# A change to a kernel

A Trainium2 kernel in raw Bass. Each change is traced through the code before it is run; then its result is given, and at the end why.

## The inputs

From the reference program:

~~~python
D_MODEL = 1024
BATCH = 1
SEQ = 256
DEPTH = 1
EPS = 1e-6
NEG_INF = -1e30
FORCE_BONUS = 1e4
NSA_HEADS = 8
NSA_KV_GROUPS = 2
NSA_HPG = NSA_HEADS // NSA_KV_GROUPS
NSA_HEAD_DIM = 64
CMP_BLOCK = 32
CMP_STRIDE = 16
CMP_HIDDEN = 128
SEL_BLOCK = 64
SEL_TOPK = 16
N_LOCAL_FORCED = 2
WINDOW = 512
SEL_Q_CHUNK = 64
Q_BLOCK = 128
MLA_HEADS = 8
MLA_Q_LORA = 256
MLA_KV_LORA = 128
MLA_NOPE_DIM = 64
MLA_ROPE_DIM = 32
MLA_V_DIM = 64
ROPE_THETA = 10000.0
PEER_HEADS = 8
PEER_N_KEYS = 128
PEER_N_EXPERTS = PEER_N_KEYS * PEER_N_KEYS
PEER_QUERY_DIM = 256
PEER_TOPK = 16
PEER_TOKEN_CHUNK = 256
NSA_Q_W = NSA_HEADS * NSA_HEAD_DIM
NSA_KV_W = NSA_KV_GROUPS * NSA_HEAD_DIM
NSA_GATE_W = 3 * NSA_HEADS
MLA_OUT_W = MLA_HEADS * MLA_V_DIM
IN_SPLITS = (NSA_Q_W, NSA_KV_W, NSA_KV_W, NSA_KV_W, NSA_KV_W, NSA_KV_W, NSA_KV_W, NSA_GATE_W,
             MLA_Q_LORA, MLA_KV_LORA, MLA_ROPE_DIM, D_MODEL, D_MODEL)
IN_WIDTH = sum(IN_SPLITS)
~~~

The reference program's inputs, by name, type and shape:

~~~text
x: float32 [1, 256, 1024]
positions: int32 [1, 256]
norm1_g: float32 [1, 1024]
w_in: float32 [1, 1024, 3768]
nsa_cmp_pos_k: float32 [1, 32, 64]
nsa_cmp_w1_k: float32 [1, 2048, 128]
nsa_cmp_w2_k: float32 [1, 128, 64]
nsa_cmp_pos_v: float32 [1, 32, 64]
nsa_cmp_w1_v: float32 [1, 2048, 128]
nsa_cmp_w2_v: float32 [1, 128, 64]
mla_q_norm_g: float32 [1, 256]
mla_kv_norm_g: float32 [1, 128]
mla_w_uq: float32 [1, 256, 768]
mla_w_ukv: float32 [1, 128, 1024]
w_branch_nsa: float32 [1, 512, 1024]
w_branch_mla: float32 [1, 512, 1024]
w_out: float32 [1, 1024, 1024]
norm2_g: float32 [1, 1024]
peer_w_query: float32 [1, 1024, 2048]
peer_sub_keys_1: float32 [1, 128, 128]
peer_sub_keys_2: float32 [1, 128, 128]
peer_expert_down: float32 [1, 16384, 1024]
peer_expert_up: float32 [1, 16384, 1024]
norm_f_g: float32 [1024]
~~~

## The kernel

This version passes the check below. Parts that the changes do not touch are left out, as marked.

~~~python
from contextlib import ExitStack
import numpy as np
import concourse.bass as bass
from concourse import mybir
F32 = mybir.dt.float32
U32 = mybir.dt.uint32
I32 = mybir.dt.int32
ALU = mybir.AluOpType
ACT = mybir.ActivationFunctionType
AXX = mybir.AxisListType.X
P = 128
DM = 1024
# ... lines 13 to 16 left out
NH = 8
# ... lines 18 to 20 left out
NK = 128
TOP = 16
EPS = 1e-6
NEG = -1e30
LOWEST = -3e38
GELU_C = 0.044715
GELU_S = float(np.sqrt(2.0 / np.pi))
RING = 8
SLOTS = TOP
STEPS = 2 * NH
LAST = STEPS - 1
DIAGS = SLOTS
LAG = 5
PICKS = 4
ADDED = (1, 3, 5, 7, 9, 11)
HALVED = (13, 14, 15)
WEIGHED = [k for k in range(SLOTS) if k not in ADDED + HALVED]
TAIL = STEPS * SLOTS - SLOTS - LAG
# ... lines 39 to 43 left out
class Steps:
    def __init__(self, eng, sem):
        self.eng, self.sem, self.n, self.turn = eng, sem, 0, 0
    def link(self, ins):
        ins.then_inc(self.sem, 1)
        self.n += 1
        self.eng.wait_ge(self.sem, self.turn + self.n)
    def mark(self, ins):
        ins.then_inc(self.sem, 1)
        self.n += 1
    def wait(self):
        self.eng.wait_ge(self.sem, self.turn + self.n)
def bc(ap, dims):
    return bass.AP(ap.tensor, ap.offset, [list(ap.ap[0])] + [list(d) for d in dims])
def up_place(n):
    if n < TAIL:
        return False, n % RING, n // RING + 1
    i = n - TAIL
    turn, i = i // (2 * RING), i % (2 * RING)
    if i % 2:
        return True, i // 2, STEPS * SLOTS // RING + 1 + turn
    slot = (TAIL + i // 2) % RING
    return False, slot, (TAIL + i // 2) // RING + 1 + turn
def block_program(nc, a, out):
    ctx = ExitStack()
    with ctx:
# ... lines 70 to 80 left out
        pool_bd = sb("pool_bd", 6400)
# ... lines 82 to 87 left out
        io16 = sb("io16", 16)
# ... lines 89 to 116 left out
        S_sb = [in_q(2, 256) for _ in range(2)]
        P_sb = [in_q(2, 256) for _ in range(2)]
        PT_sb = [in_q(512) for _ in range(2)]
        o_nsa = [in_q(512) for _ in range(2)]
# ... lines 121 to 137 left out
        w1 = [in_w(16, P) for _ in range(2)]
        kvc = [in_w(256) for _ in range(2)]
        kk = [[in_w(256) for _ in range(2)] for _ in range(2)]
        blk = [in_w(16, 32) for _ in range(2)]
        mla_tok = in_w(2, MLA_W)
        ropt = [in_w(12, 16) for _ in range(2)]
# ... lines 144 to 151 left out
        ring_up = view(region_w, 4096, RING, 1024)
        at[0] = 0
        def in_b(*dims):
            v = view(pool_bd, at[0], *dims)
            at[0] += int(np.prod(dims))
            return v
        qT = in_b(4, 256)
        keyT = [in_b(256) for _ in range(2)]
        val = [in_b(2, P) for _ in range(2)]
        qnT = in_b(4, 256)
        knT = in_b(4, 256)
        vml = in_b(2, 512)
        peT = in_b(3, 256)
        VBD = in_b(512)
# ... lines 166 to 168 left out
        maskC = sb("maskC", 32)
        blkmask = sb("blkmask", 8)
        PTc = sb("PTc", 256)
        coef = sb("coef", 64)
        sums = sb("sums", 56)
        mxs = sb("mxs", 8)
        assert at[0] <= 6400, at[0]
        at[0] = 0
        q_tok = in_b(256)
        q_T = in_b(256)
        top_v = in_b(2, TOP)
        top_if = in_b(2, TOP)
        scrap = in_b(256)
        cand = in_b(256)
        scrap2 = in_b(256)
        hot = in_b(512)
        ts_v = in_b(TOP)
# ... lines 186 to 192 stand in the diff
        d_stat = in_b(16)
        assert at[0] <= 5376
        top_i = sb("top_i", 32, U32)
        pos_i = sb("pos_i", 16, U32)
        ab_i = sb("ab_i", 32, U32)
        chosen = [sb(f"chosen{b}", TOP, U32) for b in range(PICKS)]
        pos_i32 = sb("pos_i32", 2, I32)
        x_in = [sem(f"x_in{t}") for t in range(2)]
        win_in = [sem(f"win_in{b}") for b in range(2)]
        win_q_in = sem("win_q_in")
        g1_in = sem("g1_in")
        vec_in, mla_w_in, cmp_w_in, g2_in, sk_sem, pos_in = (sem(n) for n in (
            "vec_in", "mla_w_in", "cmp_w_in", "g2_in", "sk_sem", "pos_in"))
        wbn_in, wbm_in, wo_in, wq_in, gf_in = (sem(n) for n in ("wbn_in", "wbm_in", "wo_in", "wq_in", "gf_in"))
        wq01_in = sem("wq01_in")
        kk_in = sem("kk_in")
        id_ready, mask_ready, const_ready = sem("id_ready"), sem("mask_ready"), sem("const_ready")
# ... lines 210 to 231 left out
        mg_mm, mg_cp, wo_mm, h_ready = sem("mg_mm"), sem("mg_cp"), sem("wo_mm"), sem("h_ready")
        ssq2, xt2_mm, xt2_cp, back_mm = sem("ssq2"), sem("xt2_mm"), sem("xt2_cp"), sem("back_mm")
        q_mm, q_cp, qt_mm, qt_cp, key_mm = (sem(n) for n in ("q_mm", "q_cp", "qt_mm", "qt_cp", "key_mm"))
        qd_cp = sem("qd_cp")
        keys_read, top_ready, exp_ready, soft_ready = (sem(n) for n in ("keys_read", "top_ready", "exp_ready", "soft_ready"))
        chosen_ready = sem("chosen_ready")
        dn_in = [sem(f"dn_in{r}") for r in range(RING)]
        up_in = [sem(f"up_in{r}") for r in range(RING)]
        dn_used, up_used = sem("dn_used"), sem("up_used")
        poly_ready, tanh_ready, cof_ready, diag_ready = (sem(n) for n in ("poly_ready", "tanh_ready", "cof_ready", "diag_ready"))
# ... lines 242 to 245 left out
        own_dve, own_act, own_pool = sem("own_dve"), sem("own_act"), sem("own_pool")
        UNITS = [(kind, t, j) for kind in ("sel", "win", "mla") for t in range(2) for j in range(4)]
# ... lines 248 to 269 left out
        def tile_of(s):
            return s // NH
        def expert_bank(s, half):
            return 2 * tile_of(s) + half
# ... lines 274 to 281 left out
        RSTD, GELU_C2, GELU_S1, HALF = 18, 36, 38, 40
        def per_token(what, t):
            return stat[:, what + t:what + t + 1]
        cols = [slice(half * 512, (half + 1) * 512) for half in range(2)]
        def up_row(n, at=slice(0, DM)):
            low, slot, _ = up_place(n)
# ... lines 288 to 293 left out
        def _(sp):
# ... lines 295 to 353 left out
        def _(pool):
# ... lines 355 to 360 left out
            def rstd(dst, src, n):
                own.link(pool.tensor_scalar(out=dst, in0=src, scalar1=1.0 / n, scalar2=EPS, op0=ALU.mult, op1=ALU.add))
# ... lines 363 to 367 left out
            for j in range(16):
                pool.memset(ang[:, 0, j:j + 1], float(np.float32(10000.0) ** np.float32(-2.0 * j / ROPE)))
            own.link(pool.iota(io16[:, :], [[1, 16]], base=0, channel_multiplier=0, allow_small_or_imprecise_dtypes=True))
# ... lines 371 to 407 left out
            own.link(pool.affine_select(out=blkmask[:, :], in_=blkmask[:, :], compare_op=ALU.is_ge, fill=0.0, base=15,
                                        pattern=[[16, 8]], channel_multiplier=-1))
            pool.engine_nop().then_inc(mask_ready, 1)
            def rstd_h(t):
                pool.wait_ge(ssq2, 2 * t + 2)
                own.link(pool.tensor_tensor(out=stat[:, 16 + t:17 + t], in0=stat[:, 32 + 2 * t:33 + 2 * t],
                                            in1=stat[:, 33 + 2 * t:34 + 2 * t], op=ALU.add))
                of_h = per_token(RSTD, t)
                own.link(rstd(of_h, stat[:, 16 + t:17 + t], DM))
                pool.tensor_scalar(out=per_token(GELU_C2, t), in0=of_h, scalar1=of_h, scalar2=GELU_C, op0=ALU.mult, op1=ALU.mult).then_inc(rstd2, 1)
                pool.tensor_scalar(out=per_token(GELU_S1, t), in0=of_h, scalar1=GELU_S, scalar2=None, op0=ALU.mult).then_inc(rstd2, 1)
                pool.tensor_scalar(out=per_token(HALF, t), in0=of_h, scalar1=0.5, scalar2=None, op0=ALU.mult).then_inc(rstd2, 1)
            rstd_h(0)
            def gather(row, arrived, table, k, s):
                pool.indirect_dma_start(
                    out=row, out_offset=None, in_=table,
# ... lines 424 to 435 stand in the diff
            def up(n):
                s, k = n // SLOTS, n % SLOTS
                low, slot, turn = up_place(n)
                if n >= TAIL + 2 * RING:
                    pool.wait_ge(up_used, n - 2 * RING + 1)
                elif low:
                    pool.wait_ge(dn_used, (STEPS - 1) * SLOTS + RING + slot + 1)
                elif n >= TAIL:
                    pool.wait_ge(up_used, TAIL - RING + (n - TAIL) // 2 + 1)
# ... lines 445 to 465 stand in the diff
                if n == 10 * SLOTS:
                    pool.wait_ge(ssq3, 1)
                    rstd(stat[:, 26:27], stat[:, 24:25], DM).then_inc(rstd3, 1)
                up(n)
                for _ in range(2):
                    if done <= n + SLOTS + LAG and done < STEPS * SLOTS:
                        down(done)
                        done += 1
            pool.wait_ge(ssq3, 2)
            own.link(pool.tensor_scalar(out=stat[:, 25:26], in0=stat[:, 29:30], scalar1=DM * EPS, scalar2=None, op0=ALU.add))
            pool.wait_ge(ssq3, 3)
            own.link(pool.tensor_scalar(out=stat[:, 27:28], in0=stat[:, 28:29], scalar1=stat[:, 25:26], scalar2=1.0 / DM,
                                        op0=ALU.add, op1=ALU.mult))
            pool.tensor_tensor(out=stat[:, 27:28], in0=stat[:, 27:28], in1=stat[:, 63:64], op=ALU.pow).then_inc(rstd3, 1)
        @block.scalar
        def _(act):
# ... lines 482 to 485 left out
            act.activation(gt[:, 1, DM:2 * DM], xs[:, 1, :], ACT.Square, accum_out=stat[:, 1:2]).then_inc(ssq[1], 1)
# ... lines 487 to 502 left out
            for t in range(2):
                act.activation(rope[:, t, 0:8, :], mla_tok[:, t, 0:256].rearrange("p (a b) -> p a b", a=8), ACT.Square,
                               accum_out=stat[:, 4 + 2 * t:5 + 2 * t]).then_inc(ssq_mla, 1)
                act.activation(rope[:, t, 8:12, :], mla_tok[:, t, 256:384].rearrange("p (a b) -> p a b", a=4), ACT.Square,
                               accum_out=stat[:, 5 + 2 * t:6 + 2 * t]).then_inc(ssq_mla, 1)
# ... lines 508 to 520 left out
            mla_scale = float(np.float32(QKW ** -0.5))
# ... lines 522 to 543 left out
            done = 2
            for n, (kind, t, j) in enumerate(UNITS):
# ... lines 546 to 549 left out
                for e, h in enumerate(heads(kind, j)):
                    at_sum = (n // 4) * 8 + h
                    act.activation(P_sb[n % 2][:, e, 0:K], S_sb[n % 2][:, e, 0:K], ACT.Exp,
                                   bias=mxs[:, 4 * (n % 2) + 2 + e:4 * (n % 2) + 3 + e],
                                   accum_out=sums[:, at_sum:at_sum + 1]).then_inc(p_ready, 1)
                while KC * (done + 1) <= gate_upto(n - 1):
                    gate_tanh(act, done)
                    done += 1
            while done < 8:
                gate_tanh(act, done)
                done += 1
# ... lines 561 to 564 left out
            def mergedT_copy(t):
                for half in range(2):
                    act.wait_ge(mg_mm, 2 * t + half + 1)
                    copy(xTv[:, 4 * half:4 * half + 4, tok_rows[t]],
                         banks[mg_bank(t, half)][:, :].rearrange("p (a b) -> p a b", a=4), 0.5).then_inc(mg_cp, 1)
            def square_h(t):
                for half in range(2):
                    act.wait_ge(h_ready, 2 * t + half + 1)
                    at_sum = 32 + 2 * t + half
                    act.activation(mla_gate(t, half), xs[:, t, cols[half]], ACT.Square, accum_out=stat[:, at_sum:at_sum + 1]).then_inc(ssq2, 1)
# ... lines 575 to 582 left out
            def back_copy():
                for half in range(2):
                    act.wait_ge(back_mm, half + 1)
                    own.mark(copy(xn1[:, cols[half]], banks[xt2_bank(1, half)][:, :]))
            def fill_xn1():
                own.wait()
                act.wait_ge(dn_used, NH * SLOTS)
# ... lines 590 to 596 left out
                copy(q_tok, banks[6][:, 0:256]).then_inc(q_cp, 1)
            def queryT_copy(p):
                act.wait_ge(qt_mm, p)
                copy(q_T, banks[6][:, 256:512]).then_inc(qt_cp, 1)
            def softmax_exp(p):
                act.wait_ge(top_ready, p + 1)
                act.activation(soft[p % 2], ts_v, ACT.Exp, bias=d_stat[:, 0:1], scale=per_token(RSTD, tile_of(p)),
                               accum_out=d_stat[:, 1:2]).then_inc(exp_ready, 1)
            def gelu_tanh(s):
                act.wait_ge(poly_ready, s + 1)
                act.activation(gel[:, 1, :], gel[:, 0, :], ACT.Tanh, scale=per_token(GELU_S1, tile_of(s))).then_inc(tanh_ready, 1)
            def diagonal(k, s):
                if k == 0:
                    act.wait_ge(cof_ready, s + 1)
                if s > 0:
                    act.wait_ge(up_used, (s - 1) * SLOTS + k + 1)
                act.activation(diag[:, k, :], ident[:, :], ACT.Copy, scale=cof[s % 2][:, k:k + 1]).then_inc(diag_ready, 1)
# ... lines 614 to 622 stand in the diff
            queryT_copy(2)
            gelu_tanh(0)
            for s in range(LAST):
                for k in range(SLOTS):
                    if s == NH - 4 and k == SLOTS - 1:
                        scaledT_copy(1)
                        back_copy()
                    diagonal(k, s)
                if s == 0:
                    query_copy(3)
                    queryT_copy(3)
                    square_h(1)
                if s == NH + 1:
                    act.wait_ge(hy_ready, 1)
                    act.activation(gt[:, 1, 0:DM], xs[:, 0, :], ACT.Square, accum_out=stat[:, 24:25]).then_inc(ssq3, 1)
                if s + 2 < STEPS:
                    softmax_exp(s + 2)
                if s + 4 < STEPS:
# ... lines 641 to 645 left out
            for k in WEIGHED:
                diagonal(k, LAST)
            for nth, k in enumerate(HALVED):
                diagonal(k, LAST)
            for half in (1, 0):
                act.wait_ge(hy_ready, 3 - half)
                act.activation(gt[:, 1, cols[half]], xs[:, 1, cols[half]], ACT.Square,
                               accum_out=stat[:, 28 + half:29 + half]).then_inc(ssq3, 1)
# ... lines 654 to 657 left out
        def _(dve):
# ... lines 659 to 661 left out
            dve.tensor_tensor_reduce(out=gt[:, 0, DM:2 * DM], in0=xs[:, 0, :], in1=xs[:, 0, :], scale=1.0, scalar=0.0,
                                     op0=ALU.mult, op1=ALU.add, accum_out=stat[:, 0:1]).then_inc(ssq[0], 1)
# ... lines 664 to 667 left out
            for n in range(4):
                t, half = n // 2, n % 2
                dve.wait_ge(xt_mm, n + 1)
                dve.tensor_tensor(out=xTv[:, 4 * half:4 * half + 4, tok_rows[t]],
                                  in0=banks[2 + n % 2][:, :].rearrange("p (a b) -> p a b", a=4),
                                  in1=bc(g1c[:, 4 * half:4 * half + 1], [[1, 4], [0, P]]), op=ALU.mult).then_inc(xt_cp, 1)
# ... lines 674 to 689 left out
            c2 = float(np.float32(two_pi - c1))
            c3 = float(two_pi - c1 - c2)
            magic = 12582912.0
            link(dve.tensor_scalar(out=ang[:, 1, :], in0=ang[:, 4, :], scalar1=float(1.0 / two_pi), scalar2=None, op0=ALU.mult))
            link(dve.tensor_scalar(out=ang[:, 1, :], in0=ang[:, 1, :], scalar1=magic, scalar2=None, op0=ALU.add))
            link(dve.tensor_scalar(out=ang[:, 1, :], in0=ang[:, 1, :], scalar1=magic, scalar2=None, op0=ALU.subtract))
            for c in (c1, c2, c3):
                link(dve.scalar_tensor_tensor(out=ang[:, 4, :], in0=ang[:, 1, :], scalar=-c, in1=ang[:, 4, :], op0=ALU.mult, op1=ALU.add))
            link(dve.tensor_scalar(out=ang[:, 3, :], in0=ang[:, 4, :], scalar1=float(np.pi / 2), scalar2=None, op0=ALU.add))
            link(dve.tensor_scalar(out=ang[:, 2, :], in0=ang[:, 3, :], scalar1=float(np.pi), scalar2=two_pi, op0=ALU.is_gt, op1=ALU.mult))
# ... lines 700 to 702 left out
            for t in range(2):
                dve.wait_ge(mt_mm, t + 1)
                dve.tensor_tensor(out=mlaT[:, :, tok_rows[t]], in0=banks[2 + t][:, 0:384].rearrange("p (a b) -> p a b", a=3),
                                  in1=bc(gmc[:, 0:1], [[1, 3], [0, P]]), op=ALU.mult).then_inc(mt_cp, 1)
            dve.wait_ge(kk_in, 8 * 16)
            dve.wait_ge(mask_ready, 17)
            for v in range(2):
                for g in range(2):
                    dve.tensor_tensor(out=blk[v][:, :, 16 * g:16 * g + 15],
                                      in0=bc(kk[v][g][:, 0:1], [[2, 16], [16, 15]]),
                                      in1=bc(pos_row[:, v, 0:1], [[1, 16], [0, 15]]), op=ALU.add).then_inc(blk_ready, 1)
# ... lines 714 to 716 left out
            for t in range(2):
                src = bc(mla_tok[:, t, 384:385], [[0, 4], [1, ROPE]])
# ... lines 719 to 725 left out
                cos = bc(trig[:, 0, t, 0:1], [[0, 12], [1, 16]])
                sin = bc(trig[:, 1, t, 0:1], [[0, 12], [1, 16]])
# ... lines 728 to 734 left out
                dve.tensor_tensor(out=x2, in0=x2, in1=ropt[0], op=ALU.add).then_inc(own_dve, 1)
# ... lines 736 to 744 left out
            link(dve.tensor_scalar(out=cmpw[:, 1, :], in0=cmpw[:, 1, :], scalar1=GELU_C, scalar2=1.0, op0=ALU.mult, op1=ALU.add))
            dve.tensor_tensor(out=cmpw[:, 1, :], in0=cmpw[:, 1, :], in1=cmpw[:, 0, :], op=ALU.mult).then_inc(hid_u, 1)
            dve.wait_ge(hid_t, 1)
            link(dve.scalar_tensor_tensor(out=cmpw[:, 3, :], in0=cmpw[:, 2, :], scalar=1.0, in1=cmpw[:, 0, :], op0=ALU.add, op1=ALU.mult))
            link(dve.tensor_scalar(out=cmpw[:, 4, :], in0=cmpw[:, 3, :], scalar1=0.5, scalar2=None, op0=ALU.mult))
            dve.tensor_copy(hvrep.rearrange("p (g j n) -> p g j n", g=2, j=4),
                            bc(cmpw[:, 4, 32:33], [[16, 2], [0, 4], [1, 16]])).then_inc(hid_ready, 1)
            dve.wait_ge(kc_cp, 1)
            dve.tensor_tensor(out=VBD.rearrange("p (h d) -> p h d", h=NH), in0=bc(banks[2][:, 64:65], [[0, NH], [1, HD]]),
                              in1=bc(blkmask[:, 0:1], [[1, NH], [0, HD]]), op=ALU.mult).then_inc(vbd_ready, 1)
            dve.wait_ge(a_cp, 10)
            link(dve.tensor_scalar(out=nsag[:, :], in0=nsag[:, :], scalar1=0.5, scalar2=0.5, op0=ALU.mult, op1=ALU.add))
            def heads_scaled(dst, src, scal):
                return dve.tensor_tensor(out=dst.rearrange("p (h d) -> p h d", h=NH), in0=src.rearrange("p (h d) -> p h d", h=NH),
                                         in1=bc(scal, [[1, NH], [0, HD]]), op=ALU.mult)
            for t in range(2):
# ... lines 761 to 763 left out
                link(dve.tensor_tensor(out=sc, in0=banks[t][:, 0:P], in1=biasC[:, t * P:(t + 1) * P], op=ALU.add))
                link(dve.tensor_reduce(out=coef[:, 32:40], in_=sc3, axis=AXX, op=ALU.max))
                dve.tensor_tensor(out=sc3, in0=sc3, in1=bc(coef[:, 32:33], [[1, NH], [0, 16]]), op=ALU.subtract).then_inc(sc_max, 1)
                dve.wait_ge(sc_max, t + 1)
            for t in range(2):
                sc3 = Sc[:, t * P:(t + 1) * P].rearrange("p (h n) -> p h n", h=NH)
                dve.wait_ge(sc_exp, t + 1)
                link(dve.tensor_tensor(out=sc3, in0=sc3, in1=bc(maskC[:, 16 * t:16 * t + 1], [[0, NH], [1, 16]]), op=ALU.mult))
                dve.engine_nop().then_inc(pc_ready, 1)
                cc = coef[:, 8 * t:8 * t + 8]
                link(dve.tensor_reduce(out=cc, in_=sc3, axis=AXX, op=ALU.add))
# ... lines 775 to 784 left out
            def combine(gi):
                kind, t, _ = UNITS[4 * gi]
# ... lines 787 to 795 left out
                dve.tensor_tensor(out=o_nsa[t], in0=o_nsa[t], in1=o_tmp, op=ALU.add).then_inc(o_done, 1)
                dve.wait_ge(o_done, gi + 1)
            N = len(UNITS)
            for n in range(N + 3):
# ... lines 800 to 806 left out
                if n < N:
# ... lines 808 to 812 left out
                    for e, h in enumerate(heads(kind, j)):
                        bias = maskM[:, t * P:t * P + K] if kind == "mla" else biasN[:, h, t * P:t * P + K]
                        m = 4 * (n % 2) + e
                        dve.tensor_tensor_reduce(out=S_sb[n % 2][:, e, 0:K], in0=banks[e][:, 0:K], in1=bias,
                                                 scale=1.0, scalar=LOWEST, op0=ALU.add, op1=ALU.max, accum_out=mxs[:, m:m + 1]).then_inc(own_dve, 1)
# ... lines 818 to 824 left out
            def gated(t, n):
                dve.wait_ge(y_mm, 4 * t + n + 1)
                part = gt[:, t, n * 512:(n + 1) * 512]
                dve.scalar_tensor_tensor(out=part, in0=part, scalar=1.0, in1=banks[y_bank(t, n)][:, :], op0=ALU.add,
                                         op1=ALU.mult).then_inc(y_used, 1)
            def merge(t, half):
                dve.wait_ge(y_used, 4 * t + half + 3)
                part = gt[:, t, cols[half]]
                dve.tensor_tensor(out=part, in0=part, in1=mla_gate(t, half), op=ALU.add).then_inc(merged, 1)
            def residual(t, half):
                dve.wait_ge(wo_mm, 2 * t + half + 1)
                part = xs[:, t, cols[half]]
                dve.tensor_tensor(out=part, in0=part, in1=banks[wo_bank(t, half)][:, :], op=ALU.add).then_inc(h_ready, 1)
            def scaledT_copy(half):
                dve.wait_ge(xt2_mm, half + 1)
                dve.tensor_tensor(out=oTv[:, 4 * half:4 * half + 4, tok_rows[0]],
                                  in0=banks[xt2_bank(0, half)][:, :].rearrange("p (a b) -> p a b", a=4),
                                  in1=bc(g2c[:, 4 * half:4 * half + 1], [[1, 4], [0, P]]), op=ALU.mult).then_inc(xt2_cp, 1)
# ... lines 843 to 848 left out
            for half in range(2):
                residual(0, half)
                scaledT_copy(half)
            def top16(*searches):
                for values, index, src, scratch in searches:
                    own.mark(dve.max(values[:, 0:8], src))
                yield
                own.wait()
                for values, index, src, scratch in searches:
                    own.mark(dve.match_replace(scratch, values[:, 0:8], src, LOWEST))
                for values, index, src, scratch in searches:
                    own.mark(dve.max_index(index[:, 0:8], values[:, 0:8], src))
                yield
                own.wait()
                for values, index, src, scratch in searches:
                    own.mark(dve.max(values[:, 8:16], scratch))
                yield
                own.wait()
                for values, index, src, scratch in searches:
                    own.mark(dve.max_index(index[:, 8:16], values[:, 8:16], scratch))
                yield
            def highest(p):
                t = tile_of(p)
# ... lines 872 to 929 stand in the diff
                                    banks[7][:, half * NK:(half + 1) * NK], scrap[:, half * NK:(half + 1) * NK])
                                   for half in range(2)])
                own.wait()
                dve.tensor_copy(top_if.rearrange("p a b -> p (a b)"), top_i[:, :]).then_inc(keys_read, 1)
                own.mark(dve.tensor_tensor(out=cand.rearrange("p (a b) -> p a b", a=TOP), in0=bc(top_v[:, 0, 0:1], [[1, TOP], [0, TOP]]),
                                           in1=bc(top_v[:, 1, 0:1], [[0, TOP], [1, TOP]]), op=ALU.add))
                yield
                own.wait()
                if p > 0:
                    dve.wait_ge(exp_ready, p)
                yield from top16((ts_v, pos_i, cand, scrap2))
                own.wait()
                highest(p)
                own.mark(dve.tensor_scalar(out=ab_i[:, 0:TOP], in0=pos_i[:, :], scalar1=4, scalar2=None, op0=ALU.logical_shift_right))
                own.mark(dve.tensor_scalar(out=ab_i[:, TOP:2 * TOP], in0=pos_i[:, :], scalar1=15, scalar2=None, op0=ALU.bitwise_and))
                yield
                own.wait()
                own.mark(dve.tensor_copy(ab_f.rearrange("p a b -> p (a b)"), ab_i[:, :]))
                yield
                own.wait()
                hot4 = hot.rearrange("p (h a b) -> p h a b", h=2, a=TOP)
                own.mark(dve.tensor_tensor(out=hot4, in0=bc(ab_f[:, 0, 0:1], [[TOP, 2], [1, TOP], [0, TOP]]),
                                           in1=bc(io16[:, 0:1], [[0, 2], [0, TOP], [1, TOP]]), op=ALU.is_equal))
                yield
                own.wait()
                dve.wait_ge(keys_read, p + 1)
                own.mark(dve.tensor_tensor(out=hot4, in0=hot4, in1=bc(top_if[:, 0, 0:1], [[TOP, 2], [0, TOP], [1, TOP]]), op=ALU.mult))
                yield
                own.wait()
                own.mark(dve.tensor_reduce(out=r12.rearrange("p h a -> p (h a)"), in_=hot.rearrange("p (q b) -> p q b", b=TOP), axis=AXX, op=ALU.add))
                yield
                own.wait()
                if p >= PICKS:
                    dve.wait_ge(up_used, (p - PICKS + 1) * SLOTS)
                dve.scalar_tensor_tensor(out=chosen[p % PICKS][:, :], in0=r12[:, 0, :], scalar=float(NK), in1=r12[:, 1, :],
                                         op0=ALU.mult, op1=ALU.add).then_inc(chosen_ready, 1)
                yield
            CHOOSE_TURNS = 15
            AHEAD = 7
            def softmax(p):
                dve.wait_ge(exp_ready, p + 1)
                link(dve.reciprocal(d_stat[:, 2:3], d_stat[:, 1:2]))
                link(dve.tensor_scalar(out=soft[p % 2], in0=soft[p % 2], scalar1=d_stat[:, 2:3],
                                       scalar2=per_token(HALF, tile_of(p)), op0=ALU.mult, op1=ALU.mult))
            def dot(k, s):
# ... lines 975 to 987 stand in the diff
            def add_y(t, half):
                part = xs[:, t, cols[half]]
                return dve.tensor_tensor(out=part, in0=part, in1=banks[2 * t + half][:, :], op=ALU.add)
            def add_row(k, at=slice(0, DM)):
                arrived, count = up_landed(LAST * SLOTS + k)
                dve.wait_ge(arrived, count)
                return dve.scalar_tensor_tensor(out=xs[:, 1, at], in0=up_row(LAST * SLOTS + k, at), scalar=cof[1][:, k:k + 1],
                                                in1=xs[:, 1, at], op0=ALU.mult, op1=ALU.add)
            def norm_f(t, at=slice(0, DM)):
                dve.scalar_tensor_tensor(out=xs[:, t, at], in0=xs[:, t, at], scalar=stat[:, 26 + t:27 + t], in1=gfb[:, at],
# ... lines 998 to 1027 stand in the diff
                        own.mark(add_y(0, 1))
                        own.wait()
                        dve.engine_nop().then_inc(hy_ready, 1)
                    if s == NH + 4 and k == 8:
# ... lines 1032 to 1043 stand in the diff
            dve.wait_ge(up_used, LAST * SLOTS + len(WEIGHED))
            link(add_y(1, 1))
            for k in HALVED[:-1]:
                link(add_row(k, cols[1]))
            add_row(HALVED[-1], cols[1]).then_inc(hy_ready, 1)
            dve.wait_ge(half_used, 1)
            add_y(1, 0).then_inc(hy_ready, 1)
            dve.wait_ge(hy_ready, 2)
            dve.tensor_tensor(out=out1(1), in0=xs[:, 1, cols[1]], in1=gfb[:, cols[1]], op=ALU.mult).then_inc(hg_ready, 1)
            dve.wait_ge(hy_ready, 3)
            link(dve.tensor_tensor(out=out1(0), in0=xs[:, 1, cols[0]], in1=gfb[:, cols[0]], op=ALU.mult))
            dve.wait_ge(rstd3, 2)
            dve.tensor_scalar(out=out1(0), in0=out1(0), scalar1=stat[:, 27:28], scalar2=None,
                              op0=ALU.mult).then_inc(out_ready, 1)
        @block.tensor
        def _(pe):
            idn = ident[:, :]
# ... lines 1061 to 1179 left out
            for t in range(2):
                if t == 1:
                    pe.wait_ge(pe_cp, 1)
                for h in range(NH):
# ... lines 1184 to 1186 left out
                    if h == 3:
                        own.mark(last)
                        gate_step(GATE_HID + 2 + t)
                        own.wait()
# ... lines 1191 to 1220 left out
            def turn(n):
# ... lines 1222 to 1225 left out
                elif n == 1:
# ... lines 1227 to 1260 left out
            for n in range(N + 3):
# ... lines 1262 to 1269 left out
                for rest in work:
                    rest()
# ... lines 1272 to 1293 left out
            def w_out_part(t, half, ks):
                pe.wait_ge(mg_cp, 2 * t + max(ks) // 4 + 1)
# ... lines 1296 to 1316 left out
            def query(p):
                t, head = tile_of(p), p % NH
# ... lines 1319 to 1331 left out
            def key_scores(p):
                pe.wait_ge(qt_cp, p + 1)
                if not isinstance(p, int) or p > 0:
                    pe.wait_ge(keys_read, p)
                for half in range(2):
                    last = mm(banks[7][:, half * P:(half + 1) * P], q_T[:, half * P:(half + 1) * P], skT[:, half * P:(half + 1) * P])
                last.then_inc(key_mm, 1)
            def weigh(k, s, start=False, stop=(), nth=None):
                pe.wait_ge(diag_ready, s * SLOTS + (k if nth is None else nth) + 1)
                n = s * SLOTS + k
# ... lines 1342 to 1346 left out
            def weigh_half(k, nth, stop):
                pe.wait_ge(diag_ready, LAST * SLOTS + nth + 1)
                n = LAST * SLOTS + k
                arrived, count = up_landed(n)
                pe.wait_ge(arrived, count)
                return mm(banks[expert_bank(LAST, 0)][:, :], diag[:, k, :], up_row(n, cols[0]), False, stop)
# ... lines 1353 to 1380 left out
            key_scores(0)
            back(0, xn_in)
            branch(1, 0)
            branch(1, 1)
            query(1)
            branch(1, 2)
            queryT(1)
            branch(1, 3)
            key_scores(1)
            for half in range(2):
                mergedT(1, half)
            pe.wait_ge(y_used, 8)
            for ks in (range(4), range(4, 8)):
                for half in range(2):
                    w_out_part(1, half, ks)
            pe.wait_ge(wq_in, 16)
# ... lines 1397 to 1403 stand in the diff
                for half in range(2):
                    last = mm(banks[2 * t + half][:, :], diag[:, k, :], ring_up[:, k % RING, cols[half]], False, False)
                last.then_inc(up_used, 1)
            def query_turn(t, head, p):
                pe.wait_ge(xt2_cp, 2 * t + 2)
                pe.wait_ge(q_cp, p - 1)
                for k in range(KC):
                    last = mm(banks[6][:, 0:256], oTv[:, k, tok_rows[t]], wq[:, k, bass.ds(head * 256, 256)], k == 0, k == KC - 1)
                last.then_inc(q_mm, 1)
            def step_turn(t, s, ask=None, ahead=0):
                for n in range(SLOTS):
                    k = (n + ahead) % SLOTS
                    at_step = s - 1 if n + ahead < 0 else s + 1 if n + ahead >= SLOTS else s
                    weigh_turn(t, k, at_step)
                    if ask is not None:
                        if k == 5:
# ... lines 1420 to 1424 left out
            for k in range(SLOTS - 1):
# ... lines 1426 to 1445 left out
            weigh(SLOTS - 1, NH - 1, stop=(0, 1))
# ... lines 1447 to 1449 left out
            with pe.Fori(NH + 4, LAST - 1) as i:
                step_turn(1, i, ahead=1)
            for k in range(1, SLOTS):
                weigh(k, LAST - 1)
            for nth, k in enumerate(WEIGHED):
                weigh(k, LAST, stop=(1,) if k == WEIGHED[-1] else (), nth=nth)
# ... lines 1456 to 1464 left out
def kernel(**inputs):
    import concourse.bacc as bacc
    from concourse.bass_utils import run_bass_kernel_spmd as run
# ... lines 1468 to 1479 left out
~~~

## The check

Each version is built for the chip and then run in the instruction-level simulator with its race detector on. The run must end, and the outputs must be finite and agree with the reference within bounds. A version can fail by a data race, a semaphore race, a deadlock, NaN or inf, wrong values, a read of memory that it has not written, or a refusal by the build. The simulator fills memory that was never written with NaN and refuses most reads of bytes that still belong to an earlier tile. The race detector takes semaphore waits and drains, with what follows from them, as order. Queue order serves between TensorE's matmuls and transposes, except in the row-tile case below; on another engine it does not order a compute instruction's write after an earlier compute instruction's read, whatever the distance. It also counts as data races, when nothing orders them, two engines on one PSUM bank and 32-partition quadrant, reads included; two matmuls from different row tiles of one tiling mode into one bank and quadrant; and two Pool instructions in which different Q7 cores both read or both write the same 16 partitions, the cores being counted from each operand's start partition. A wait on an engine's compute instruction covers its earlier compute instructions. Most reads of SBUF or PSUM bytes last written under another tensor's name are refused, padding included.

## Change 1, to the kernel above

~~~diff
--- before.py
+++ after.py
@@ -186,7 +186,7 @@
         ab_f = in_b(2, TOP)
         r12 = in_b(2, TOP)
         soft = [in_b(TOP) for _ in range(2)]
-        hdn = in_b(TOP)
+        hdn = [in_b(TOP) for _ in range(2)]
         gel = in_b(3, TOP)
         cof = [in_b(TOP) for _ in range(2)]
         diag = in_b(DIAGS, P)
@@ -424,12 +424,10 @@
                     in_offset=bass.IndirectOffsetOnAxis(ap=chosen[s % PICKS][:, k:k + 1], axis=0)).then_inc(arrived, 16)
             def down(n):
                 s, k = n // SLOTS, n % SLOTS
-                if n == 0:
-                    pool.wait_ge(chosen_ready, 1)
-                elif n == RING:
-                    pool.wait_ge(chosen_ready, 2)
+                if s < 2 and k % 8 == 0:
+                    pool.wait_ge(chosen_ready, n // 8 + 1)
                 elif k == 0:
-                    pool.wait_ge(chosen_ready, s + 2)
+                    pool.wait_ge(chosen_ready, s + 3)
                 if n >= RING:
                     pool.wait_ge(dn_used, n - RING + 1)
                 gather(ring_dn[k % RING], dn_in[k % RING], a["expert_down"], k, s)
@@ -445,21 +443,21 @@
                 elif n >= RING:
                     pool.wait_ge(up_used, n - RING + 1)
                 gather(up_row(n), up_landed(n)[0], a["expert_up"], k, s)
-            for n in range(14):
+            for n in range(13):
                 if n == RING // 2:
                     pool.wait_ge(y_mm, 6)
                 down(n)
             pool.wait_ge(y_mm, 8)
             for n in range(4):
                 up(n)
-                down(14 + n)
-            for n in range(18, 22):
+                down(13 + n)
+            for n in range(17, 20):
                 down(n)
             pool.wait_ge(wo_mm, 4)
             for n in range(4, RING):
                 up(n)
-                down(18 + n)
-            done = 18 + RING
+                down(16 + n)
+            done = 16 + RING
             for n in range(RING, STEPS * SLOTS):
                 if n == SLOTS:
                     rstd_h(1)
@@ -614,9 +612,9 @@
             mergedT_copy(0)
             square_h(0)
             first_query_copy()
+            softmax_exp(0)
             query_copy(1)
             queryT_copy(1)
-            softmax_exp(0)
             mergedT_copy(1)
             softmax_exp(1)
             query_copy(2)
@@ -872,58 +870,86 @@
                 dve.wait_ge(rstd2, 3 * t + 3)
                 dve.tensor_scalar(out=d_stat[:, 0:1], in0=ts_v[:, 0:1], scalar1=-1.0, scalar2=per_token(RSTD, t),
                                   op0=ALU.mult, op1=ALU.mult).then_inc(top_ready, 1)
-            def decode(ranks, shift):
+            def decode(p, ranks, shift):
                 n = 1 << shift
                 ab3 = [v.rearrange("p (a b) -> p a b", a=2)[:, :, ranks] for v in (ab_i[:, :], ab_f.rearrange("p a b -> p (a b)"))]
                 own.mark(dve.tensor_scalar(out=ab_i[:, ranks], in0=pos_i[:, ranks], scalar1=shift, scalar2=None, op0=ALU.logical_shift_right))
                 own.mark(dve.tensor_scalar(out=ab_i[:, TOP + ranks.start:TOP + ranks.stop], in0=pos_i[:, ranks], scalar1=n - 1, scalar2=None,
                                            op0=ALU.bitwise_and))
-                own.wait()
-                link(dve.tensor_copy(ab3[1], ab3[0]))
+                yield
+                own.wait()
+                own.mark(dve.tensor_copy(ab3[1], ab3[0]))
+                yield
+                own.wait()
                 hot4 = hot[:, 0:2 * 8 * n].rearrange("p (h a b) -> p h a b", h=2, a=8)
-                link(dve.tensor_tensor(out=hot4, in0=bc(ab_f[:, 0, ranks.start:ranks.start + 1], [[TOP, 2], [1, 8], [0, n]]),
-                                       in1=bc(io16[:, 0:1], [[0, 2], [0, 8], [1, n]]), op=ALU.is_equal))
-                link(dve.tensor_tensor(out=hot4, in0=hot4, in1=bc(top_if[:, 0, 0:1], [[TOP, 2], [0, 8], [1, n]]), op=ALU.mult))
-                link(dve.tensor_reduce(out=r12[:, :, ranks], in_=hot4, axis=AXX, op=ALU.add))
-                dve.scalar_tensor_tensor(out=chosen[0][:, ranks], in0=r12[:, 0, ranks], scalar=float(NK), in1=r12[:, 1, ranks],
+                own.mark(dve.tensor_tensor(out=hot4, in0=bc(ab_f[:, 0, ranks.start:ranks.start + 1], [[TOP, 2], [1, 8], [0, n]]),
+                                           in1=bc(io16[:, 0:1], [[0, 2], [0, 8], [1, n]]), op=ALU.is_equal))
+                yield
+                own.wait()
+                own.mark(dve.tensor_tensor(out=hot4, in0=hot4, in1=bc(top_if[:, 0, 0:1], [[TOP, 2], [0, 8], [1, n]]), op=ALU.mult))
+                yield
+                own.wait()
+                own.mark(dve.tensor_reduce(out=r12[:, :, ranks], in_=hot4, axis=AXX, op=ALU.add))
+                yield
+                own.wait()
+                dve.scalar_tensor_tensor(out=chosen[p][:, ranks], in0=r12[:, 0, ranks], scalar=float(NK), in1=r12[:, 1, ranks],
                                          op0=ALU.mult, op1=ALU.add).then_inc(chosen_ready, 1)
-            def choose_first():
+                yield
+            def choose_by_eight(p):
                 best, rest = slice(0, 8), slice(8, 16)
                 keys = [banks[7][:, half * NK:(half + 1) * NK] for half in range(2)]
                 left = [scrap[:, half * NK:(half + 1) * NK] for half in range(2)]
                 index = [top_i[:, half * TOP:(half + 1) * TOP] for half in range(2)]
                 top_i3 = top_i[:, :].rearrange("p (a b) -> p a b", a=2)
-                dve.wait_ge(key_mm, 1)
+                dve.wait_ge(key_mm, p + 1)
                 for half in range(2):
                     own.mark(dve.max(top_v[:, half, best], keys[half]))
+                yield
                 own.wait()
                 few = cand[:, 0:64]
                 own.mark(dve.tensor_tensor(out=few.rearrange("p (a b) -> p a b", a=8), in0=bc(top_v[:, 0, 0:1], [[1, 8], [0, 8]]),
                                            in1=bc(top_v[:, 1, 0:1], [[0, 8], [1, 8]]), op=ALU.add))
                 for half in range(2):
                     own.mark(dve.max_index(index[half][:, best], top_v[:, half, best], keys[half]))
-                own.wait()
+                yield
+                own.wait()
+                if p > 0:
+                    dve.wait_ge(exp_ready, p)
                 own.mark(dve.tensor_copy(top_if[:, :, best], top_i3[:, :, best]))
-                link(dve.max(ts_v[:, best], few))
-                link(dve.max_index(pos_i[:, best], ts_v[:, best], few))
-                decode(best, 3)
+                own.mark(dve.max(ts_v[:, best], few))
+                yield
+                own.wait()
+                own.mark(dve.max_index(pos_i[:, best], ts_v[:, best], few))
+                yield
+                own.wait()
+                yield from decode(p, best, 3)
                 for half in range(2):
                     own.mark(dve.match_replace(left[half], top_v[:, half, best], keys[half], LOWEST))
+                yield
                 own.wait()
                 for half in range(2):
                     own.mark(dve.max(top_v[:, half, rest], left[half]))
+                yield
                 own.wait()
                 for half in range(2):
                     own.mark(dve.max_index(index[half][:, rest], top_v[:, half, rest], left[half]))
-                link(dve.tensor_tensor(out=cand.rearrange("p (a b) -> p a b", a=TOP), in0=bc(top_v[:, 0, 0:1], [[1, TOP], [0, TOP]]),
-                                       in1=bc(top_v[:, 1, 0:1], [[0, TOP], [1, TOP]]), op=ALU.add))
+                own.mark(dve.tensor_tensor(out=cand.rearrange("p (a b) -> p a b", a=TOP), in0=bc(top_v[:, 0, 0:1], [[1, TOP], [0, TOP]]),
+                                           in1=bc(top_v[:, 1, 0:1], [[0, TOP], [1, TOP]]), op=ALU.add))
+                yield
+                own.wait()
                 dve.tensor_copy(top_if[:, :, rest], top_i3[:, :, rest]).then_inc(keys_read, 1)
-                link(dve.match_replace(scrap2, ts_v[:, best], cand, LOWEST))
-                link(dve.max(ts_v[:, rest], scrap2))
-                highest(0)
-                link(dve.max_index(pos_i[:, rest], ts_v[:, rest], scrap2))
-                dve.wait_ge(keys_read, 1)
-                decode(rest, 4)
+                own.mark(dve.match_replace(scrap2, ts_v[:, best], cand, LOWEST))
+                yield
+                own.wait()
+                own.mark(dve.max(ts_v[:, rest], scrap2))
+                yield
+                own.wait()
+                highest(p)
+                own.mark(dve.max_index(pos_i[:, rest], ts_v[:, rest], scrap2))
+                yield
+                own.wait()
+                dve.wait_ge(keys_read, p + 1)
+                yield from decode(p, rest, 4)
             def choose(p):
                 dve.wait_ge(key_mm, p + 1)
                 yield from top16(*[(top_v[:, half, :], top_i[:, half * TOP:(half + 1) * TOP],
@@ -975,13 +1001,15 @@
                 dve.wait_ge(dn_in[k % RING], (2 * s + k // RING + 1) * 16)
                 row = ring_dn[k % RING]
                 dve.tensor_tensor_reduce(out=row, in0=xn_ps[:, :], in1=row, scale=1.0, scalar=0.0,
-                                         op0=ALU.mult, op1=ALU.add, accum_out=hdn[:, k:k + 1]).then_inc(dn_used, 1)
+                                         op0=ALU.mult, op1=ALU.add, accum_out=hdn[s % 2][:, k:k + 1]).then_inc(dn_used, 1)
+            def polynomial(s):
+                dve.wait_ge(dn_used, (s + 1) * SLOTS)
+                dots = hdn[s % 2]
+                link(dve.scalar_tensor_tensor(out=gel[:, 0, :], in0=dots, scalar=per_token(GELU_C2, tile_of(s)), in1=dots, op0=ALU.mult, op1=ALU.mult))
+                dve.scalar_tensor_tensor(out=gel[:, 0, :], in0=gel[:, 0, :], scalar=1.0, in1=dots, op0=ALU.add, op1=ALU.mult).then_inc(poly_ready, 1)
             def coefficients(s):
-                dve.wait_ge(dn_used, (s + 1) * SLOTS)
-                link(dve.scalar_tensor_tensor(out=gel[:, 0, :], in0=hdn, scalar=per_token(GELU_C2, tile_of(s)), in1=hdn, op0=ALU.mult, op1=ALU.mult))
-                dve.scalar_tensor_tensor(out=gel[:, 0, :], in0=gel[:, 0, :], scalar=1.0, in1=hdn, op0=ALU.add, op1=ALU.mult).then_inc(poly_ready, 1)
                 dve.wait_ge(tanh_ready, s + 1)
-                link(dve.scalar_tensor_tensor(out=gel[:, 2, :], in0=gel[:, 1, :], scalar=1.0, in1=hdn, op0=ALU.add, op1=ALU.mult))
+                link(dve.scalar_tensor_tensor(out=gel[:, 2, :], in0=gel[:, 1, :], scalar=1.0, in1=hdn[s % 2], op0=ALU.add, op1=ALU.mult))
                 if s >= 2:
                     dve.wait_ge(diag_ready, (s - 1) * SLOTS)
                 dve.tensor_tensor(out=cof[s % 2], in0=gel[:, 2, :], in1=soft[s % 2], op=ALU.mult).then_inc(cof_ready, 1)
@@ -998,30 +1026,42 @@
                                          op0=ALU.mult, op1=ALU.mult).then_inc(out_ready, 1)
             dve.wait_ge(q_mm, 2)
             dve.tensor_copy(q_T[:, P:2 * P], first_qT[1]).then_inc(qd_cp, 1)
-            choose_first()
+            for _ in choose_by_eight(0):
+                pass
             for n in range(2):
                 gated(1, n)
-            softmax(0)
             picking = None
             for s in range(STEPS):
                 if tile_of(s) != tile_of(s - 1) or s == 0:
                     dve.wait_ge(xn_in, 2 * tile_of(s) + 2)
-                if s < 2:
-                    picking = choose(s + 1)
                 for k in range(SLOTS):
                     dot(k, s)
-                    if s >= 2 and k == SLOTS - AHEAD:
-                        picking = choose(s + 2) if s + 2 < STEPS else None
-                    if s == 1 and k == SLOTS - AHEAD:
-                        picking = choose(3)
+                    if s > 0 and k == 0:
+                        coefficients(s - 1)
+                        softmax(s)
+                    if s == 1 and k == 0:
+                        for half in range(2):
+                            residual(1, half)
                     if s == 0 and k in (3, 5):
                         half = (k - 3) // 2
                         gated(1, 2 + half)
                         merge(1, half)
-                    if picking is not None and (s > 0 or k > 2):
+                    if s == 0 and k == 5:
+                        picking = choose_by_eight(1)
+                    if s == 1 and k == 0:
+                        picking = choose(2)
+                    if s >= 1 and k == SLOTS - AHEAD:
+                        picking = choose(s + 2) if s + 2 < STEPS else None
+                    if picking is not None:
                         next(picking, None)
-                        if s < 2 and k < CHOOSE_TURNS // 2 + 4 - 3 * s:
+                        if s < 2 and k < SLOTS - AHEAD or s == 0:
                             next(picking, None)
+                        if s == 0 and k < 9:
+                            next(picking, None)
+                    if s == 0 and k == SLOTS - 1:
+                        for _ in picking:
+                            pass
+                        softmax(0)
                     if s == NH + 1 and k == 8:
                         dve.wait_ge(up_used, NH * SLOTS)
                         own.mark(add_y(0, 0))
@@ -1032,12 +1072,8 @@
                         dve.wait_ge(gf_in, 16)
                         dve.wait_ge(rstd3, 1)
                         norm_f(0)
-                coefficients(s)
-                if s + 1 < STEPS:
-                    softmax(s + 1)
-                if s == 0:
-                    for half in range(2):
-                        residual(1, half)
+                polynomial(s)
+            coefficients(LAST)
             dve.wait_ge(cof_ready, LAST + 1)
             for k in ADDED:
                 link(add_row(k))
@@ -1397,7 +1433,6 @@
             query(2)
             queryT(2)
             key_scores(2)
-            pe.wait_ge(mg_cp, 4)
             def weigh_turn(t, k, s):
                 pe.wait_ge(diag_ready, s * SLOTS + k + 1)
                 pe.wait_ge(up_in[k % RING], (2 * s + k // RING + 1) * 16)
~~~

### Trace

1. Hunks in order.
 - hdn becomes two 16-word buffers in pool_bd.
 - `down` waits on chosen_ready with new counts.
 - The Pool prologue issues 13 early gathers, and `done` starts at 24.
 - ACT moves `softmax_exp(0)` ahead of `query_copy(1)`.
 - `decode` and `choose_first` become generators, `choose_by_eight(p)`, used for p = 0 and 1. They touch bank 7, top_v, top_if, ts_v, pos_i, hot, r12, chosen, keys_read, top_ready and exp_ready.
 - `dot` writes hdn[s % 2], and `polynomial` is split from `coefficients`.
 - The DVE step loop runs coefficients(s-1) and softmax(s) after dot(0, s). `softmax(0)` moves to s = 0, k = 15, and residual(1) moves to s = 1.
 - PE loses `pe.wait_ge(mg_cp, 4)`.

2. Space in words: 256+256+32+32+256+256+256+512+16 = 1872. Adding ab_f 32, r12 32, soft 32, hdn 32, gel 48, cof 32, diag 2048 and d_stat 16 gives 4144, against `assert at[0] <= 5376`. It fits. Everything is a view of pool_bd, so no tensor name changes.

3. Does every chosen_ready wait match its batch? choose_by_eight(0) raises it to 1 and 2, choose_by_eight(1) to 3 and 4, and choose(2) to 5. The waits are n = 0: 1, n = 8: 2, n = 16: 3, n = 24: 4, and for s = 2, `s + 3` = 5. At s = 15 it is 18, and choose(15) gives 4 + 14 = 18. The counts agree.

4. Pool prologue: down 0..12, then up 0 with down 13 through up 3 with down 16, then down 17..19. After the wo_mm wait come up 4 with down 20 through up 7 with down 23. `done = 16 + RING` = 24, so none is skipped or repeated. down(19) waits for dn_used 12, which DVE reaches inside s = 0.

5. Can the first coefficient close a cycle? up(8) waits for up_used 1, which needs diag 1 and cof_ready 1, now issued after dot(0, 1). That dot needs dn_in[0] at (2+0+1)*16 = 48, from down(16). down(16) precedes the wo_mm wait and needs dn_used 9 and chosen_ready 3, both raised in s = 0. No cycle there.

6. Does DVE block at s = 0, k = 5? gated(1, 3) and merge(1, 1) are issued before the generator starts. It waits for key_mm 2. PE key_scores(1) needs qt_cp 2 and keys_read 1. The latter comes from choose_by_eight(0), the former from ACT queryT_copy(1) behind softmax_exp(0), which needs only top_ready 1. The generator's exp_ready 1 also comes from that ACT instruction, and with the old ACT order it would have stood behind query_copy(1). It progresses.

7. tanh_ready 1 is needed at s = 1, k = 0. ACT first does softmax_exp(1) (top_ready 2, already given), query_copy(2) and queryT_copy(2). PE reaches query(2) after w_out_part(1, ...), which waits for y_used 8 and mg_cp up to 2+1+1 = 4. That inner wait also covers the removed mg_cp 4. key_scores(2) wants keys_read 2, given during s = 0. residual(1) comes after softmax(1), and its wo_mm does not depend on it. No stall.

8. Does hdn survive its later reader? dots of step 1 write hdn[1] while coefficients(0) reads hdn[0]. Step 2's dot(0, 2) writes hdn[0] after coefficients(0), whose link and later own waits complete its reader. gel[:, 1] is rewritten by tanh(1) only after poly_ready 2, which follows coefficients(0). Both are closed.

9. Bank 7: key_scores(1) overwrites it after keys_read 1. That increment sits on the top_if copy, which comes after the match_replace that reads keys, and a wait on an engine's compute instruction covers its earlier compute ones. These hold.

10. Next, d_stat, a single buffer for all p. ACT writes it in `softmax_exp(p)`: `accum_out=d_stat[:, 1:2]`. DVE reads it in `softmax(p)`: `dve.reciprocal(d_stat[:, 2:3], d_stat[:, 1:2])`. So softmax(p) must finish before softmax_exp(p+1) starts. That exp's own wait is for top_ready p + 2, raised by DVE's highest(p+1).
 Steady state: choose(s+2) starts at k = 9 of step s and takes 7 turns there. highest follows 4+1+4 = 9 yields, so it is turn 10, at k = 2 of step s+1. softmax(s+1) ran at k = 0 with links, so top_ready then orders the exp after it.
 s = 1: softmax(1) runs at k = 0 before `picking = choose(2)` on that trip. Also ordered.

11. Is p = 0 ordered too? Previously `softmax(0)` stood before the loop, ahead of choose(1). Now at s = 0, k = 15 the code reads `for _ in picking: pass` and then `softmax(0)`. By then choose_by_eight(1) has run to its end, including `highest(p)` with p = 1, which raises top_ready to 2. From there ACT is free: mergedT_copy(1) waits only for mg_mm 3 and 4, fed by merge at k = 3 and 5, and softmax_exp(1) waits for top_ready 2. It writes soft[1] and d_stat[:, 1:2].
 softmax(0) waits only for `exp_ready, p + 1` = 1, met long before. No wait puts the reciprocal before ACT's accumulator write, nor the write before the reciprocal. The dn_in waits of the dots trace to gathers that need chosen_ready, dn_used and y_mm, none raised by softmax_exp(1).
 So an ACT write and a DVE read of d_stat[:, 1:2] are unordered. If exp(1) lands first, the normaliser of head 0 is head 1's sum, which is also a wrong value.

12. soft itself is double-buffered: softmax(0) touches soft[0], exp(1) soft[1], and exp(2) waits for top_ready 3 from step 1. The conflict is confined to the sum column.

13. Weighing: the counts, space and deadlock paths close. The unordered pair on d_stat[:, 1:2] exists on every schedule, because no semaphore joins the two. The value error depends on timing and is met later than the detector's report. The forecast is a data race between ACT's softmax_exp(1) accumulator output and DVE's softmax(0) reciprocal.

Verdict before the run: it fails with a data race (chance of passing: 4 in 100).

### Result

The version failed with a data race.

~~~text
RaceCondition: Single-core race (core 0)
READ(pool_bd) without proper synchronization with prior op WRITE(pool_bd) which is Activation instruction #115, but this READ is only synchronized with Activation instructions through #112.
Prior Instruction I-2667 : ACT Activation wait:S[top_ready]>=2 out=[dt.float32@pool_bd_set+1952:[[6400, 128], [1, 16]], dt.float32@pool_bd_set+4129:[[6400, 128], [1, 1]]] in=[dt.float32@pool_bd_set+1856:[[6400, 128], [1, 16]], dt.float32@pool_bd_set+4128:[[6400, 128], [1, 1]], dt.float32@stat_set+18:[[64, 128], [1, 1]], 0] func=ActivationFunctionType.Exp  update:S[exp_ready]++1
Current Instruction I-3920 : DVE Reciprocal wait:S[exp_ready]>=1 out=[dt.float32@pool_bd_set+4130:[[6400, 128], [1, 1]]] in=[dt.float32@pool_bd_set+4129:[[6400, 128], [1, 1]]]  update:S[own_dve]++1
~~~

## Trying a fix

Step 11 found this fault. The message's write is `softmax_exp(1)`, released by top_ready 2, filling d_stat[:, 1:2] at word 4129. Its read is the reciprocal of `softmax(0)`, which waits only for exp_ready 1. The reciprocal must precede `highest(1)`.

~~~diff
--- before.py
+++ after.py
@@ -1048,4 +1048,5 @@
                         merge(1, half)
                     if s == 0 and k == 5:
+                        softmax(0)
                         picking = choose_by_eight(1)
                     if s == 1 and k == 0:
@@ -1062,5 +1063,4 @@
                         for _ in picking:
                             pass
-                        softmax(0)
                     if s == NH + 1 and k == 8:
                         dve.wait_ge(up_used, NH * SLOTS)
~~~

`softmax(0)` now finishes, through its links, before the generator of head 1 can raise top_ready to 2, so `softmax_exp(1)` comes after the reciprocal. Its only wait, exp_ready 1, is one the generator makes anyway, so no new cycle appears. Counts and space are unchanged, and soft[0] is still scaled before `coefficients(0)`. The remaining risk is a second fault in the new Pool prologue or in left-out lines, hidden by this report. Chance of passing: 86 in 100.

The patched version passed the check.

The pass confirms that calling `softmax(0)` before `choose_by_eight(1)` starts closes the race and that no second fault shows under this check; the patched version was not run on a chip. The patch cures the fault, giving up the late place of `softmax(0)`. "must precede" is too strong: a sum column per head parity is another repair. "Its only wait, exp_ready 1" is false: its links wait on DVE's own count too.

## Why change 1 failed

The deciding rule is that engines run in parallel and only semaphores order them; the Trainium skill's architecture page, "The Big Picture", states it. Before the change, `softmax(0)` stood ahead of the loop and of `choose(1)`, so its linked reciprocal was complete before the second exp could be released. A chip could be harmed too: if the second exp lands first, head 0 is normalised by head 1's sum. That value error was not run.

The trace in hindsight. Step 11 decided it, after step 10 had named the shared sum column and the order that top_ready must carry. The patched version keeps the chosen_ready counts, the prologue, the two hdn buffers and the removed mg_cp wait, so the doubts of steps 3 to 9 are settled for the simulator; it also keeps the later softmax order of step 10. Step 7 leans partly on left-out lines for wo_mm, and step 11 on left-out lines for mg_mm. Step 11's "waits only for" is also loose: `softmax(0)` waits on DVE's own count through its links, which does not order it against ACT's second exp.

To carry over. When a consumer is moved past the stage that releases the next producer, check each single-buffered scratch column it reads, such as an accumulator output. A wait for the old producer's count does not hold back the next one.
